# A change to a kernel

A Trainium2 kernel in Tile. Each change is traced through the code before it is run; then its result is given, and at the end why.

## The inputs

From the reference program:

~~~python
D_MODEL = 2048
BATCH = 1
SEQ = 256
DEPTH = 1
CHUNK = 64
SB_HEADS = 8
SB_HEAD_DIM = 128
SB_WIDTH = SB_HEADS * SB_HEAD_DIM
Q_BLOCK = 128
SGU_GROUPS = 8
SGU_GROUP_DIM = 128
SGU_WIDTH = SGU_GROUPS * SGU_GROUP_DIM
SGU_BLOCK = 128
N_BRANCHES = 2
IN_COLS = 3 * SB_WIDTH + 2 * SGU_WIDTH + N_BRANCHES * D_MODEL
N_GROUPS = 4
EXPERTS_PER_GROUP = 8
N_EXPERTS = N_GROUPS * EXPERTS_PER_GROUP
TOP_K_INNER = 2
D_EXPERT = 512
EXPERT_BLOCK = 128
LN_EPS = 1e-5
DEEPNORM_ALPHA = (2.0 * DEPTH) ** 0.25
DEEPNORM_BETA = (8.0 * DEPTH) ** -0.25
kernel_name = "chunk_causal_hybrid_sb_sgu_hmoe_deepnorm"
_drawn_inputs = setup_inputs
def setup_inputs(seed: int = 0) -> dict:
    key = jax.random.key(seed)
    ks = jax.random.split(key, 24)
    f32 = jnp.float32
    d = D_MODEL
    def nrm(k, shape, scale):
        return jax.random.normal(k, shape, f32) * scale
    return {
        "x": nrm(ks[0], (BATCH, SEQ, d), 1.0),
        "c": nrm(ks[1], (BATCH, d), 1.0),
        "w_ada": nrm(ks[2], (DEPTH, d, 6 * d), d ** -0.5),
        "b_ada": nrm(ks[3], (DEPTH, 6 * d), 0.01),
        "w_in": nrm(ks[4], (DEPTH, d, IN_COLS), d ** -0.5),
        "sgu_w": nrm(ks[5], (DEPTH, SGU_GROUPS, SGU_BLOCK, SGU_BLOCK), 0.5 * SGU_BLOCK ** -0.5),
        "sgu_b": 1.0 + nrm(ks[6], (DEPTH, SGU_GROUPS, SGU_BLOCK), 0.02),
        "sgu_ln_g": 1.0 + nrm(ks[7], (DEPTH, SGU_WIDTH), 0.02),
        "sgu_ln_b": nrm(ks[8], (DEPTH, SGU_WIDTH), 0.02),
        "w_proj_a": nrm(ks[9], (DEPTH, SB_WIDTH, d), SB_WIDTH ** -0.5),
        "w_proj_b": nrm(ks[10], (DEPTH, SGU_WIDTH, d), SGU_WIDTH ** -0.5),
        "w_out": nrm(ks[11], (DEPTH, d, d), DEEPNORM_BETA * d ** -0.5),
        "ln1_g": 1.0 + nrm(ks[12], (DEPTH, d), 0.02),
        "ln1_b": nrm(ks[13], (DEPTH, d), 0.02),
        "w_group": nrm(ks[14], (DEPTH, d, N_GROUPS), d ** -0.5),
        "b_group": nrm(ks[15], (DEPTH, N_GROUPS), 0.01),
        "w_router": nrm(ks[16], (DEPTH, d, N_EXPERTS), d ** -0.5),
        "b_router": nrm(ks[17], (DEPTH, N_EXPERTS), 0.01),
        "w_gate": nrm(ks[18], (DEPTH, N_EXPERTS, d, D_EXPERT), d ** -0.5),
        "w_up": nrm(ks[19], (DEPTH, N_EXPERTS, d, D_EXPERT), d ** -0.5),
        "w_down": nrm(ks[20], (DEPTH, N_EXPERTS, D_EXPERT, d), DEEPNORM_BETA * D_EXPERT ** -0.5),
        "ln2_g": 1.0 + nrm(ks[21], (DEPTH, d), 0.02),
        "ln2_b": nrm(ks[22], (DEPTH, d), 0.02),
    }
def setup_inputs(seed=0):
    import zlib
    import numpy as np
    out = dict(_drawn_inputs(seed))
    spreads = {}
    factors = {'b_ada': 4.654,
     'sgu_b': 8.0,
     'sgu_ln_g': 36.078,
     'sgu_ln_b': 36.112,
     'b_group': 64.0,
     'b_router': 19.984,
     'ln2_g': 7.489,
     'ln2_b': 7.803}
    for name, (base, spread) in spreads.items():
        noise = np.random.default_rng([zlib.crc32(name.encode()), seed]).standard_normal(out[name].shape)
        drawn = base * np.exp(spread * noise) if base else spread * noise
        out[name] = __import__('jax').numpy.asarray(drawn.astype(out[name].dtype))
    for name, factor in factors.items():
        out[name] = (out[name] * factor).astype(out[name].dtype)
    return out
~~~

## The kernel

This version passes the check below. Parts that the changes do not touch are left out, as marked.

~~~python
import math
from contextlib import ExitStack
import concourse.bass as bass
import concourse.tile as tile
from concourse import mybir
from concourse._compat import with_exitstack
F32 = mybir.dt.float32
F32R = mybir.dt.float32r
I32 = mybir.dt.int32
AF = mybir.ActivationFunctionType
ALU = mybir.AluOpType
AX = mybir.AxisListType
D = 2048
KT = 16
NT = 2
T = 256
H = 8
G = 8
NE = 32
EPS = 1e-5
ALPHA = 2.0 ** 0.25
FAR = 1000.0
NST = 4
NW = 6
NM8 = 8
NMORE = 2
ADA3 = (2, 1, 0, 0, 1, 1, 0, 1, 1, 1)
ADAM = (1, 1, 1, 1, 1, 1, 1, 1, 2, 1, 1, 1, 1, 1, 1, 1)
ADAO = (1, 1, 1, 1)
PACE0 = (2, 2, 0, 0, 0, 0, 0, 0, 0, 0)
PACE1 = (1, 1, 1, 0, 1, 1, 1, 2, 1, 0)
PACE2 = (0, 2, 2, 1, 1, 0, 1, 1, 1, 0)
# ... lines 33 to 38 stand in the diff
    nc = tc.nc
    E = mybir.EngineType
    ctx.enter_context(tc.manual_schedule(engines={E.SP, E.Pool}))
    cp = ctx.enter_context(tc.tile_pool(name="consts", bufs=1))
    wk = ctx.enter_context(tc.tile_pool(name="work", bufs=1))
    ps = ctx.enter_context(tc.tile_pool(name="psum", bufs=1, space=bass.MemoryType.PSUM))
    V, S, P, TE = nc.vector, nc.scalar, nc.gpsimd, nc.tensor
    def m8(name, dt=F32):
        return wk.tile([128, D], dt, name=name, tag="m8", bufs=NM8)
    def w8(name, dt=F32):
        return wk.tile([128, D], dt, name=name, tag="w", bufs=NW)
    def k4(name, dt=F32):
        return wk.tile([128, 1024], dt, name=name, tag="k4", bufs=1)
    def k2(name, dt=F32):
        return wk.tile([128, 512], dt, name=name, tag="k2", bufs=4)
    def k1(name, dt=F32):
        return wk.tile([128, 256], dt, name=name, tag="k1", bufs=5)
    def pa(name):
        return ps.tile([128, 512], F32, name=name, tag="pa", bufs=4)
    def pb(name):
        return ps.tile([128, 512], F32, name=name, tag="pb", bufs=4)
    def blocks(t, n=4):
        return [t[:, 512 * i:512 * (i + 1)] for i in range(n)]
    def row_bcast(v):
        return bass.AP(tensor=v.tensor, offset=v.offset, ap=[[0, 128], [1, D]])
    ring = [cp.tile([128, D], F32, name=f"ring{i}") for i in range(NST)]
    at = [0]
    def chunk(src, cond=None):
        t = ring[at[0] % len(ring)]
        at[0] += 1
        dst = t if len(src.shape) == 2 else t.rearrange("p (a b) -> p a b", a=src.shape[1])
        if cond is None:
            nc.sync.dma_start(dst, src)
        else:
            nc.sync.dma_start(dst, src, cond=cond)
        return t
    cact = cp.tile([128, KT], F32, name="cact")
    S.dma_start(cact, c_t)
    bcol = cp.tile([128, 6 * KT], F32, name="bcol")
    S.dma_start(bcol, b_adac)
    brc = cp.tile([36, 1], F32, name="brc")
    S.dma_start(brc, b_r)
    lnc = cp.tile([128, 2, G], F32, name="lnc")
    S.dma_start(lnc, sgu_ln)
    wr = cp.tile([128, KT, 36], F32, name="wr")
    S.dma_start(wr, w_r)
    l1c = cp.tile([128, 3, KT], F32, name="l1c")
    S.dma_start(l1c[:, 0:2], ln1_c)
    ones = cp.tile([128, 128], F32, name="ones")
    V.memset(ones, 1.0)
    V.memset(l1c[:, 2:3], 1.0)
    before = cp.tile([128, 128], F32, name="before")
    P.affine_select(before, ones, [[1, 128]], ALU.is_gt, 0.0, base=0, channel_multiplier=-1)
    notbefore = cp.tile([128, 128], F32, name="notbefore")
    V.tensor_scalar(notbefore, before, -1.0, 1.0, op0=ALU.mult, op1=ALU.add)
    ident = cp.tile([128, 128], F32, name="ident")
    P.affine_select(ident, ones, [[1, 128]], ALU.is_equal, 0.0, base=0, channel_multiplier=-1)
    quart = cp.tile([128, 1], F32, name="quart")
    V.memset(quart, 0.0)
    for r in range(4):
        V.memset(quart[32 * r:32 * r + 1], 1.0)
    eps = cp.tile([128, 1], F32, name="eps")
    V.memset(eps, EPS)
    desc = cp.tile([128, 8], F32, name="desc")
    P.iota(desc, pattern=[[-1, 8]], base=8, channel_multiplier=0, allow_small_or_imprecise_dtypes=True)
    slotc = cp.tile([128, 11], F32, name="slotc")
    V.memset(slotc, -1.0)
    for r in range(4):
        P.iota(slotc[32 * r:32 * r + 32, 0:1], pattern=[[0, 1]], base=0, channel_multiplier=1,
               allow_small_or_imprecise_dtypes=True)
    for h in range(2):
        P.iota(slotc[64 * h:64 * h + 64, 1 + h:9:2], pattern=[[64, 4]], base=32, channel_multiplier=1,
               allow_small_or_imprecise_dtypes=True)
        P.iota(slotc[64 * h:64 * h + 64, 9 + h:10 + h], pattern=[[0, 1]], base=0, channel_multiplier=1,
# ... lines 113 to 120 stand in the diff
    ecol = cp.tile([32, 2], F32, name="ecol")
    P.iota(ecol, pattern=[[0, 2]], base=0, channel_multiplier=1, allow_small_or_imprecise_dtypes=True)
    V.memset(erow[:, 0:1], 1e6)
    V.memset(ecol[0:1, 1:2], 1e6)
    csg = cp.tile([128, KT], F32, name="csg")
    S.activation(csg, cact, AF.Silu)
    V.tensor_scalar(bcol[:, KT:2 * KT], bcol[:, KT:2 * KT], 1.0, None, op0=ALU.add)
    V.tensor_scalar(bcol[:, 4 * KT:5 * KT], bcol[:, 4 * KT:5 * KT], 1.0, None, op0=ALU.add)
    def stats(parts, name):
        st = wk.tile([128, 4, 6], F32, name=f"st_{name}", tag="st", bufs=4)
        for i, p in enumerate(parts):
            V.bn_stats(st[:, i], p)
        return moments(st, len(parts), name)
    def moments(st, n, name):
        mv = wk.tile([128, 4], F32, name=f"mv_{name}", tag="mv", bufs=4)
        V.bn_aggr(mv[:, 0:2], st[:, :n])
# ... lines 137 to 140 left out
    def turn_x():
        X = []
        for n in range(NT):
            t = m8(f"x{n}")
            nc.sync.dma_start(t, x[n * 128:(n + 1) * 128])
            X.append(t)
        for n in range(NT):
            mv = stats(blocks(X[n]), f"x{n}")
            V.tensor_scalar(X[n], X[n], mv[:, 0:1], mv[:, 2:3], op0=ALU.subtract, op1=ALU.mult)
        for kp in range(8):
            pt = pb(f"pt{kp}")
            for k in range(2):
                for n in range(NT):
                    TE.transpose(pt[:, k * 256 + n * 128:k * 256 + (n + 1) * 128],
                                 X[n][:, (2 * kp + k) * 128:(2 * kp + k + 1) * 128], ident)
            S.copy(nT[kp // 4][:, (kp % 4) * 512:(kp % 4 + 1) * 512], pt)
    def split(w):
        wh, wl = w8("wh", F32R), w8("wl", F32R)
        S.copy(wh, w)
        V.tensor_sub(wl, w, wh)
        return wh, wl
    def split_out(dh, dl, src):
        S.copy(dh, src)
        V.tensor_sub(dl, src, dh)
    def mm3(acc, lh, ll, rh, rl, first, last):
        TE.matmul(acc, lh, rh, start=first, stop=False)
        TE.matmul(acc, lh, rl, start=False, stop=False)
        TE.matmul(acc, ll, rh, start=False, stop=last)
    big = wk.tile([128, KT * SLOTS], F32R, name="hT", tag="big", bufs=1)
    hh, hl = big[:, :2 * D], big[:, 2 * D:4 * D]
    def hT(part, kt, c0=0, c1=256):
        return part[:, kt * 256 + c0:kt * 256 + c1]
    w_at = [0]
    def in_chunk():
        i = w_at[0]
        w_at[0] += 1
        return split(chunk(w_in[i]))
    def row_part(accs, parts, kts, w, c0, first, last):
        wh, wl = parts
        for k, kt in enumerate(kts):
            s = slice(k * w + c0, k * w + c0 + 512)
# ... lines 182 to 184 left out
    def col_part(accs, parts, kts, w, c0):
        wh, wl = parts
        for t in range(4):
            for k, kt in enumerate(kts):
                s = slice(k * w + c0 + t * 128, k * w + c0 + (t + 1) * 128)
                mm3(accs[t // 2][:, (t % 2) * 256:(t % 2 + 1) * 256], wh[:, s], wl[:, s], hT(hh, kt), hT(hl, kt),
                    k == 0, kt == kts[-1])
    def col_tile(name, parts=None):
        wh, wl = parts or in_chunk()
        acc = pa(name)[:, :256]
        for kt in range(KT):
            s = slice(kt * 128, (kt + 1) * 128)
            mm3(acc, wh[:, s], wl[:, s], hT(hh, kt), hT(hl, kt), kt == 0, kt == KT - 1)
        return acc
    cols = {n: cp.tile([128, KT], F32, name=n) for n in ("sh1", "sc1", "sh2", "sc2")}
    def ada_part(v, src, k0, wd):
        pg = pb(f"pg{v}")
        comp = k2(f"comp{v}")[:, :wd]
        for i, a in enumerate(src):
            w = chunk(a)
            for k in range(D // wd):
                kt = D // wd * i + k
                col, ws = csg[:, kt:kt + 1], w[:, wd * k:wd * (k + 1)]
# ... lines 208 to 240 left out
    def in_stage(kts):
        w = D // len(kts)
        first, last = kts[0] == 0, kts[-1] == KT - 1
        for kt in kts:
# ... lines 245 to 247 left out
        for dst in (None, sut, qT, kT_, vtv):
            for g in range(2):
                c0 = g * 512 % w
# ... lines 251 to 264 left out
    gate1, gate2 = [None], [None]
# ... lines 266 to 304 left out
    def grow(extra):
        nonlocal ring
        r = at[0] % len(ring)
        ring = ring[r:] + ring[:r] + extra
        at[0] = 0
    def shrink(gone):
        nonlocal ring
        r = at[0] % len(ring)
        ring = [t for t in ring[r:] + ring[:r] if not any(t is g for g in gone)]
        at[0] = 0
# ... lines 315 to 328 left out
    nc.sync.dma_start(bsg, bass.AP(tensor=sgu_b.tensor, offset=sgu_b.offset, ap=[[0, 128], [1, 1024]]))
# ... lines 330 to 393 left out
    def head_sum(b):
        for i in range(2):
            zs, sp = tall[b][i], tall[b][2 + i]
# ... lines 397 to 419 left out
    heads.enter_context(tc.manual_schedule(engines={E.PE, E.Activation, E.DVE}))
# ... lines 421 to 441 left out
    for sg in kept:
# ... lines 443 to 446 left out
    def mT(part, kt, c0=0, c1=256):
# ... lines 448 to 458 left out
        for b, (oh, ol, sg) in enumerate(((oah, oal, sa), (obh, obl, sb))):
# ... lines 460 to 468 left out
    big = wk.tile([128, KT * SLOTS], F32, name="tl", tag="big", bufs=1)
    t_ = [big[:, n * D:(n + 1) * D] for n in range(NT)]
# ... lines 471 to 482 left out
    st1 = [wk.tile([128, 4, 6], F32, name=f"st_t{n}", tag="st", bufs=4) for n in range(NT)]
    def residual(g, n, acc):
        s = slice(g * 512, (g + 1) * 512)
        y = k2("yt")
        V.tensor_mul(y, acc, g1[:, s])
        V.scalar_tensor_tensor(t_[n][:, s], t_[n][:, s], ALPHA, y, op0=ALU.mult, op1=ALU.add)
        V.bn_stats(st1[n][:, g], t_[n][:, s])
    plT = pb("plT")[:36, :256]
    def turn(kp):
        pt = pb(f"ptr{kp}")
        for k in range(2):
            for n in range(NT):
                TE.transpose(pt[:, k * 256 + n * 128:k * 256 + (n + 1) * 128],
                             t_[n][:, (2 * kp + k) * 128:(2 * kp + k + 1) * 128], ident)
        tT = k2("tT")
        S.copy(tT, pt)
        return tT
    def route(kp, tT):
        for k in range(2):
            kt = 2 * kp + k
            TE.matmul(plT, wr[:, kt], tT[:, k * 256:(k + 1) * 256], start=kt == 0, stop=kt == KT - 1)
    c4 = cp.tile([36, 4], F32, name="c4")
    rowc = cp.tile([128, 4, 36], F32, name="rowc")
    def fold_shift():
        pr0 = pb("pr0")
        for kt in range(KT):
            TE.matmul(pr0[:36, 0:1], wr[:, kt], cols["sh2"][:, kt:kt + 1], start=kt == 0, stop=kt == KT - 1)
        V.tensor_add(c4[:, 3:4], pr0[:36, 0:1], brc)
        V.tensor_mul(wr, wr, cols["sc2"][:, :, None].to_broadcast([128, KT, 36]))
    def fold_scale():
        pr1 = pb("pr1")
        for kt in range(KT):
            TE.matmul(pr1[:36, 0:3], wr[:, kt], l1c[:, :, kt], start=kt == 0, stop=kt == KT - 1)
        V.tensor_copy(c4[:, 0:3], pr1[:36, 0:3])
        V.tensor_mul(wr, wr, l1c[:, 1, :, None].to_broadcast([128, KT, 36]))
    def fold_rows():
        prc = pb("prc")
        for i in range(4):
            TE.transpose(prc[:, i * 64:i * 64 + 36], c4[:, i:i + 1].to_broadcast([36, 128]), ident[:36, :36])
        V.tensor_copy(rowc, prc[:, :256].rearrange("p (i e) -> p i e", i=4)[:, :, :36])
    for g in range(4):
        accs = [pa(f"y{g}{n}") for n in range(NT)]
        for q in range(4):
            wh, wl = split(chunk(w_o[g * 4 + q]))
            for n in range(NT):
                for k in range(4):
                    kt = 4 * q + k
                    s = slice(k * 512, (k + 1) * 512)
                    mm3(accs[n], mT(mh, kt, n * 128, n * 128 + 128), mT(ml, kt, n * 128, n * 128 + 128),
                        wh[:, s], wl[:, s], kt == 0, kt == KT - 1)
# ... lines 533 to 542 left out
                route(kp, turn(kp))
    ctx.enter_context(tc.manual_schedule(engines={E.PE, E.Activation, E.DVE}))
    xa = [w8(f"xa{n}") for n in range(NT)]
    nh = [m8(f"nh{n}", F32R) for n in range(NT)]
    nl = [m8(f"nl{n}", F32R) for n in range(NT)]
    nst = at[0] % NST
    ring = ring[nst:] + ring[:nst]
    ring += [w8(f"ringw{i}") for i in range(4)] + [m8(f"ringm{i}") for i in range(4)]
    at[0] = 0
    def sources(e):
        return [w_gu[e, c] for c in range(8)] + [w_down[e, j * 128:(j + 1) * 128] for j in range(4)]
    def load(src, cond=None, new=()):
        t = [chunk(a, None if c in new else cond) for c, a in enumerate(src)]
        return t[:8], t[8:]
    def some(i):
        return nc.sync.value_load(cnt[:1, CS + i:CS + i + 1], min_val=0, max_val=T) > 0
# ... lines 559 to 565 stand in the diff
        c = wk.tile([128, 8], F32, name=f"sc{n}", tag=f"sc{n}")
        V.scalar_tensor_tensor(xa[n], xa[n], mv[:, 2:3], l1b, op0=ALU.mult, op1=ALU.add, accum_out=c[:, 0:1])
        V.tensor_scalar(c[:, 1:2], c[:, 0:1], -1.0 / D, None, op0=ALU.mult)
        V.scalar_tensor_tensor(c[:, 6:7], mv[:, 0:1], -1.0, mv[:, 2:3], op0=ALU.mult, op1=ALU.mult)
        sc[n] = (mv, c)
    def norm_b(n):
        c = sc[n][1]
        S.activation(nh[n], xa[n], AF.Square, bias=c[:, 1:2], accum_out=c[:, 2:3])
        S.activation(c[:, 3:4], c[:, 2:3], AF.Sqrt, bias=eps, scale=1.0 / D)
    def norm_c(n):
        mv, c = sc[n]
        V.reciprocal(c[:, 4:5], c[:, 3:4])
        V.tensor_mul(c[:, 5:6], c[:, 1:2], c[:, 4:5])
    def normed(n, dst):
        c = sc[n][1]
        S.activation(dst, xa[n], AF.Identity, bias=c[:, 5:6], scale=c[:, 4:5])
    def part(n):
        mv, c = sc[n]
        V.scalar_tensor_tensor(tmp[:, n], rowc[:, 1], c[:, 6:7], rowc[:, 0], op0=ALU.mult, op1=ALU.add)
        V.scalar_tensor_tensor(tmp[:, n], rowc[:, 2], c[:, 1:2], tmp[:, n], op0=ALU.mult, op1=ALU.add)
        V.scalar_tensor_tensor(lg[:, n], pl[:, n * 64:n * 64 + 36], mv[:, 2:3], tmp[:, n], op0=ALU.mult, op1=ALU.add)
    def rt(shape, name):
        return wk.tile([128] + shape, F32, name=name, tag=name)
    lg = rt([NT, 36], "lg")
    pp = rt([2, NT, NE], "pp")
    rw = rt([2, NT, NE], "rw")
    tmp = pp.rearrange("p a n e -> p (a n e)")[:, :NT * 36].rearrange("p (n e) -> p n e", n=NT)
# ... lines 593 to 595 left out
    mvs.append(moments(st1[1], 4, "t1"))
# ... lines 597 to 601 left out
    lT = k1("lT")
    S.copy(lT[:36], plT)
    pl = pb("pl")
    for n in range(NT):
        TE.transpose(pl[:, n * 64:n * 64 + 36], lT[:36, n * 128:(n + 1) * 128], ident[:36, :36])
    ioslot = k2("ioslot")
    P.iota(ioslot, pattern=[[1, 512]], base=0, channel_multiplier=0, allow_small_or_imprecise_dtypes=True)
    norm_b(0)
    norm_a(1, mvs[1])
    norm_b(1)
    norm_c(0)
    part(0)
    part(1)
    c = sc[0][1]
    V.tensor_scalar(t_[0], xa[0], c[:, 1:2], c[:, 4:5], op0=ALU.add, op1=ALU.mult)
    norm_c(1)
# ... lines 618 to 625 stand in the diff
    V.memset(eh[:, 2:3], 0.0)
    def first_max(vals, w, name):
        m = rt([NT, 1], name + "m")
        V.tensor_reduce(m, vals, axis=AX.X, op=ALU.max)
        oh = rt([NT, w], name + "o")
        V.tensor_tensor(oh, vals, m.to_broadcast([128, NT, w]), op=ALU.is_equal)
        V.tensor_mul(oh, oh, desc[:, None, :w].to_broadcast([128, NT, w]))
        f = rt([NT, 1], name + "f")
        V.tensor_reduce(f, oh, axis=AX.X, op=ALU.max)
        V.tensor_tensor(oh, oh, f.to_broadcast([128, NT, w]), op=ALU.is_equal)
        return m, oh
    gl = lg[:, :, 0:4]
    gm, go = first_max(gl, 4, "g")
    gob = go[:, :, :, None].to_broadcast([128, NT, 4, 8])
    el = rw[:, 0].rearrange("p n (g e) -> p n g e", g=4)
    V.tensor_mul(el, lg[:, :, 4:36].rearrange("p n (g e) -> p n g e", g=4), gob)
    ig = rt([NT, 8], "ig")
    V.tensor_reduce(ig, el.rearrange("p n g e -> p n e g"), axis=AX.X, op=ALU.add)
    m1, o1 = first_max(ig, 8, "e1")
    ig2 = rt([NT, 8], "ig2")
    V.scalar_tensor_tensor(ig2, o1, -1e30, ig, op0=ALU.mult, op1=ALU.add)
    m2, o2 = first_max(ig2, 8, "e2")
    ee = rt([2, NT, NE], "ee")
    for k, o in ((0, o1), (1, o2)):
        V.tensor_tensor(ee[:, k].rearrange("p n (g e) -> p n g e", g=4), gob,
                        o[:, :, None, :].to_broadcast([128, NT, 4, 8]), op=ALU.mult)
    V.tensor_add(eh[:, 0:2], ee[:, 0], ee[:, 1])
    pcn = pb("pcn")[:NE, :128]
    for n in range(NT):
        TE.matmul(pcn, eh[:, n], ones, start=n == 0, stop=n == NT - 1)
    cntT = k1("cntT")[:NE, :128]
    V.tensor_copy(cntT, pcn)
    pk = pb("pk")
    TE.matmul(pk[:, :96], before, eh.rearrange("p a e -> p (a e)"), start=True, stop=False, skip_group_check=True)
    TE.matmul(pk[:, 32:64], ones, eh[:, 0], start=False, stop=False, skip_group_check=True)
    TE.matmul(pk[:, :96], cntT, before[:NE, None, :NE].to_broadcast([NE, 3, NE]), start=False, stop=True,
              skip_group_check=True)
    for n in range(NT):
        TE.matmul(pk[:, 96:128], ones, eh[:, n], start=n == 0, stop=n == NT - 1, skip_group_check=True)
    ge = rt([NT, 4], "ge")
    V.tensor_tensor(ge, gl, gm.to_broadcast([128, NT, 4]), op=ALU.subtract)
    S.activation(ge, ge, AF.Exp)
    w2 = rt([NT, 1], "w2")
    V.tensor_sub(w2, m2, m1)
    S.activation(w2, w2, AF.Exp)
    for n in range(NT):
        S.activation(xa[n], xa[n], AF.Copy, scale=ALPHA)
    pos = pk[:, :64].rearrange("p (n e) -> p n e", n=NT)
    for k in range(2):
        V.tensor_mul(pp[:, k], ee[:, k], pos)
    p2 = rt([2, NT], "p2")
    V.tensor_reduce(p2, pp, axis=AX.X, op=ALU.add)
    hot = k4("hot", F32R)
    for n in range(NT):
        ht = k2("ht")
# ... lines 681 to 696 stand in the diff
    V.scalar_tensor_tensor(kc[:, 0:1], cntT[:, 0:1], float(NE), ecol[:, 1:2], op0=ALU.mult, op1=ALU.subtract)
    V.tensor_tensor(srt[:, 0], pk[:NE, 64:96], ident[:NE, :NE], op=ALU.mult)
    V.tensor_scalar(kr, kr, kc[:, 0:1], None, op0=ALU.is_gt)
    V.tensor_reduce(kc[:, 2:3], srt[:, 0], axis=AX.X, op=ALU.add)
    V.tensor_reduce(kc[:, 1:2], kr, axis=AX.X, op=ALU.add)
    for j, v in ((1, kc[:, 2:3]), (0, cntT[:, 0:1]), (2, ecol[:, 0:1])):
        V.tensor_scalar(srt[:, j], place, kc[:, 1:2], v, op0=ALU.is_equal, op1=ALU.mult)
# ... lines 704 to 712 stand in the diff
        for n in range(NT):
            TE.matmul(pg, nh[n][:, s], hot[:, n * 512:(n + 1) * 512], start=n == 0, stop=False)
            TE.matmul(pg, nl[n][:, s], hot[:, n * 512:(n + 1) * 512], start=False, stop=n == NT - 1)
        if kt % 2:
            V.tensor_scalar(xs[:, kt, :512], pg, cols["sc2"][:, kt:kt + 1], cols["sh2"][:, kt:kt + 1], op0=ALU.mult,
                            op1=ALU.add)
        else:
            S.activation(xs[:, kt, :512], pg, AF.Identity, bias=cols["sh2"][:, kt:kt + 1],
                         scale=cols["sc2"][:, kt:kt + 1])
    rwe = k2("rwe")
    rwT = k2("rwT")
    def weights():
        pg_ = rt([NT, 1], "pgrp")
        V.tensor_reduce(pg_, ge, axis=AX.X, op=ALU.add)
        V.reciprocal(pg_, pg_)
        w1 = rt([NT, 1], "w1")
        V.tensor_scalar(w1, w2, 1.0, None, op0=ALU.add)
# ... lines 730 to 732 left out
        V.tensor_mul(pp[:, 0], ee[:, 0], w1.to_broadcast([128, NT, NE]))
        V.tensor_mul(pp[:, 1], ee[:, 1], w2.to_broadcast([128, NT, NE]))
        V.tensor_add(rw[:, 1], pp[:, 0], pp[:, 1])
        far = rt([NT, NE], "far")
        V.tensor_scalar(far, eh[:, 0:2], -FAR, FAR, op0=ALU.mult, op1=ALU.add)
        V.tensor_tensor(far, far, first[:, None, :].to_broadcast([128, NT, NE]), op=ALU.subtract)
        V.tensor_tensor(rw[:, 0], pos, far, op=ALU.add)
    def weights_turned():
        prt = pb("prt")
        for a in range(2):
            for n in range(NT):
                TE.transpose(prt[:32, a * 256 + n * 128:a * 256 + (n + 1) * 128], rw[:, a, n], ident)
        V.tensor_copy(rwe[:32], prt[:32, :])
        pro = pb("pro")
        TE.matmul(pro[:32], srt[:, 3], rwe[:32], start=True, stop=True)
        V.tensor_copy(rwT[:32], pro[:32, :])
    misc, y4 = m8("misc"), m8("y4")
    g64 = misc[:, :1024].rearrange("p (b c) -> p b c", b=2)
    xnb = [misc[:, 1024 + 512 * i:1536 + 512 * i].rearrange("p (k s) -> p k s", k=KT) for i in range(2)]
    ring[8:8] = [m8(f"ringl{i}") for i in range(2)]
    at[0] = 0
    def gate2_halves():
        for b in range(2):
            for h in range(2):
                j = 2 * b + h
                for r in range(2):
                    S.copy(g64[64 * h + 32 * r:64 * h + 32 * r + 32, b], gate2[0][32 * j:32 * j + 32, :])
    P.memset(y4, 0.0)
    xw = k4("xw").rearrange("p (k s) -> p k s", k=KT)
    def slot_rows(psl, col, sl=None):
        sl = k1("sl") if sl is None else sl
# ... lines 764 to 838 stand in the diff
        if rep == 128:
            lhs = lhs.to_broadcast([32, 128])
        else:
            t = k1("selt")[:32, :128]
            V.tensor_copy(t.rearrange("p (e s) -> p e s", s=rep), lhs[:, :, None].to_broadcast([32, c1 - c0, rep]))
            lhs = t
        TE.matmul(psl, lhs, rwT[:32], start=True, stop=True)
# ... lines 846 to 910 stand in the diff
                s = xa[n][:, 512 * b:512 * (b + 1)]
# ... lines 912 to 957 stand in the diff
    V.scalar_tensor_tensor(mv[:, 1], m12[:, 0], 1.0 / D, nsh, op0=ALU.mult, op1=ALU.add)
    V.tensor_scalar(mv[:, 0], m12[:, 0], 1.0 / D, None, op0=ALU.mult)
    V.tensor_mul(mv[:, 1], mv[:, 1], mv[:, 1])
    V.scalar_tensor_tensor(mv[:, 2], m12[:, 1], 1.0 / D, mv[:, 1], op0=ALU.mult, op1=ALU.subtract)
    S.activation(mv[:, 3], mv[:, 2], AF.Sqrt, bias=eps)
    for n in range(NT):
        for b in range(4):
            t = xa[n][:, 512 * b:512 * (b + 1)]
            V.scalar_tensor_tensor(t, t, mv[:, 0, n:n + 1], l2g[b], op0=ALU.subtract, op1=ALU.mult)
            if n == 0 and b == 0:
                V.reciprocal(mv[:, 3], mv[:, 3])
            V.scalar_tensor_tensor(t, t, mv[:, 3, n:n + 1], l2b[b], op0=ALU.mult, op1=ALU.add)
            if b % 2:
                nc.sync.dma_start(out[n * 128:(n + 1) * 128, 512 * b - 512:512 * (b + 1)],
                                  xa[n][:, 512 * b - 512:512 * (b + 1)])
def _lay(i):
# ... lines 974 to 977 left out
    def turned(c0, n):
        return w[:, c0:c0 + n * 128].reshape(16, 128, n, 128).transpose(2, 1, 0, 3).reshape(n, 128, 2048)
    def rows(m, c0, n):
        return m[:, c0:c0 + n * 512].reshape(4, 4, 128, n, 512).transpose(3, 0, 2, 1, 4).reshape(n * 4, 128, 2048)
# ... lines 982 to 984 left out
    first = np.stack([rows(w, c, 1) for c in (4096, 4608, 3072, 3584, 0, 512, 1024, 1536, 2048, 2560)], 1)[1:]
# ... lines 986 to 989 left out
    gu = np.stack([a("w_gate")[0], a("w_up")[0]], 2)
    gu = gu.reshape(32, 8, 2, 128, 2, 512).transpose(0, 1, 3, 2, 4, 5).reshape(32, 8, 128, 2048)
# ... lines 992 to 996 left out
    arrays = dict(
        x=a("x")[0], c_t=a("c")[0].reshape(16, 128).T, w_ada1=wa1, w_ada2=wa2, b_ada=a("b_ada")[0],
        b_adac=a("b_ada")[0].reshape(96, 128).T, w_in=w_in,
        sgu_wt=a("sgu_w")[0].transpose(2, 0, 1), sgu_b=a("sgu_b")[0],
        sgu_ln=np.stack([a("sgu_ln_g")[0], a("sgu_ln_b")[0]]).reshape(2, 8, 128).transpose(2, 0, 1),
        w_pr=pr, w_o=rows(a("w_out")[0], 0, 4), w_r=w_r,
        b_r=np.concatenate([a("b_group")[0], a("b_router")[0]])[:, None], w_gu=gu, w_down=a("w_down")[0],
        ln1_c=np.stack([a("ln1_b")[0].reshape(16, 128), a("ln1_g")[0].reshape(16, 128)]).transpose(2, 0, 1),
        ln1_g=a("ln1_g")[0], ln1_b=a("ln1_b")[0], ln2_g=a("ln2_g")[0], ln2_b=a("ln2_b")[0])
    return {n: np.ascontiguousarray(v) for n, v in arrays.items()}
def kernel(**inputs):
# ... lines 1008 to 1011 left out
    args = [nc.dram_tensor(n, v.shape, mybir.dt.from_np(v.dtype), kind="ExternalInput").ap()
            for n, v in arrays.items()]
    args.append(nc.dram_tensor("out_0", (256, 2048), F32, kind="ExternalOutput").ap())
# ... lines 1015 to 1018 left out
~~~

## The check

Each version is built for the chip and then run in the instruction-level simulator with its race detector on. The run must end, and the outputs must be finite and agree with the reference within bounds. A version can fail by a data race, a semaphore race, a deadlock, NaN or inf, wrong values, a read of memory that it has not written, or a refusal by the build. The simulator fills memory that was never written with NaN and refuses most reads of bytes that still belong to an earlier tile. Tile gives a tile its slot at its first write; tiles of one tag take their slots in the order in which the code first writes them, while other ready work may be reordered; a deadlock over slots is found when the kernel is built.

## Change 1, to the kernel above

~~~diff
--- before.py
+++ after.py
@@ -33,6 +33,7 @@
 PACE3 = (1, 1, 2, 0, 2, 0, 1, 1, 1, 0)
 HEADA = (1,) * 8
 SLOTS = 512 + 64
+WIDE = range(2, 26, 4)
 @with_exitstack
 def trunk_kernel(ctx, tc, x, c_t, w_ada1, w_ada2, b_ada, b_adac, w_in, sgu_wt, sgu_b, sgu_ln, w_pr, w_o, w_r, b_r,
                  w_gu, w_down, ln1_c, ln1_g, ln1_b, ln2_g, ln2_b, out):
@@ -113,8 +114,9 @@
                allow_small_or_imprecise_dtypes=True)
     place = cp.tile([32, NE], F32, name="place")
     V.memset(place[:, 0:1], NE - 1.0)
-    for c0, c1, st, base in ((1, 17, 2, 8), (2, 18, 2, 0), (17, 32, 1, 16)):
-        P.iota(place[:, c0:c1:st], pattern=[[1, (c1 - c0) // st]], base=base, channel_multiplier=0,
+    for c0, c1, st, base, by in ((1, 2, 1, 6, 1), (2, 26, 4, 0, 1), (3, 27, 4, 7, 3), (4, 27, 4, 8, 3), (5, 27, 4, 9, 3),
+                                 (26, 32, 1, 25, 1)):
+        P.iota(place[:, c0:c1:st], pattern=[[by, (c1 - c0 + st - 1) // st]], base=base, channel_multiplier=0,
                allow_small_or_imprecise_dtypes=True)
     erow = cp.tile([32, NE], F32, name="erow")
     P.iota(erow, pattern=[[1, NE]], base=0, channel_multiplier=0, allow_small_or_imprecise_dtypes=True)
@@ -559,7 +561,9 @@
     def load_place(i):
         e = nc.sync.value_load(cnt[:1, ES + i:ES + i + 1], min_val=0, max_val=NE - 1)
         return load([a.rearrange("a p c -> (a p) c") for a in sources(bass.ds(e, 1))], some(i), (8, 9) if i == 1 else ())
-    first_weights = load(sources(0))
+    w0 = sources(0)
+    first_weights = load(w0[7::-1] + w0[8:])
+    first_weights = first_weights[0][::-1], first_weights[1]
     sc = [None, None]
     def norm_a(n, mv):
         V.scalar_tensor_tensor(xa[n], t_[n], mv[:, 0:1], l1g, op0=ALU.subtract, op1=ALU.mult)
@@ -618,8 +622,6 @@
     normed(0, nh[0])
     normed(1, nh[1])
     normed(1, t_[1])
-    for n in range(NT):
-        P.tensor_sub(nl[n], t_[n], nh[n])
     for n in range(NT):
         V.scalar_tensor_tensor(lg[:, n], lg[:, n], sc[n][1][:, 4:5], rowc[:, 3], op0=ALU.mult, op1=ALU.add)
     eh = rt([3, NE], "eh")
@@ -681,16 +683,10 @@
         V.tensor_scalar(ht, ioslot, p2[:, 0, n:n + 1], None, op0=ALU.is_equal)
         V.scalar_tensor_tensor(hot[:, n * 512:(n + 1) * 512], ioslot, p2[:, 1, n:n + 1], ht, op0=ALU.is_equal,
                                op1=ALU.add)
-    cnt = cp.tile([128, 5 * NE + 1], I32, name="cnt")
-    CS, FS, ES = 2 * NE + 1, 3 * NE + 1, 4 * NE + 1
-    V.tensor_copy(cnt[:, :NE], pk[:, 96:128])
-    V.tensor_copy(cnt[:, NE + 1:CS], pk[:, 64:96])
+    cnt = cp.tile([128, 5 * NE + 7], I32, name="cnt")
+    CS, FS, ES, LS, AS, VM, WS = 0, NE, 2 * NE, 3 * NE, 4 * NE, 5 * NE, 5 * NE + 1
     first = rt([NE], "first")
     V.tensor_copy(first, pk[:, 64:96])
-    mc = rt([1], "mc")
-    V.tensor_reduce(mc, pk[:, 96:128], axis=AX.X, op=ALU.max)
-    V.scalar_tensor_tensor(mc, pk[:, 96:97], 64.0, mc, op0=ALU.add, op1=ALU.max)
-    V.tensor_copy(cnt[:, NE:NE + 1], mc)
     kr, kc = bcol[:32, :NE], bcol[:32, NE:NE + 4]
     srt = notbefore[:32].rearrange("p (a e) -> p a e", a=4)
     V.scalar_tensor_tensor(kr, pk[:NE, 96:128], float(NE), erow, op0=ALU.mult, op1=ALU.subtract)
@@ -704,9 +700,23 @@
     V.tensor_scalar(srt[:, 3], place, kc[:, 1:2], None, op0=ALU.is_equal)
     psrt = pb("psrt")
     TE.matmul(psrt[:, :96], ones[:NE], srt[:, 0:3].rearrange("p a e -> p (a e)"), start=True, stop=True)
-    V.tensor_copy(cnt[:, CS:], psrt[:, :96])
-    xs = wk.tile([128, KT, SLOTS], F32, name="xs", tag="big", bufs=1)
-    P.memset(xs[:, :, 512:], 0.0)
+    V.tensor_copy(cnt[:, :3 * NE], psrt[:, :96])
+    V.tensor_scalar(cnt[:, WS:WS + 6], psrt[:, NE + 2:NE + 26:4], 32.0, 512.0, op0=ALU.add, op1=ALU.min)
+    xs = big.rearrange("p (k s) -> p k s", k=KT)
+    def low(i):
+        for n in range(NT):
+            s = slice(512 * i, 512 * (i + 1))
+            V.tensor_sub(nl[n][:, s], t_[n][:, s], nh[n][:, s])
+    def left_over():
+        lv = pp[:, 0]
+        V.tensor_scalar(lv[:, 0], cnt[:, CS:CS + NE], 32.0, None, op0=ALU.is_gt)
+        V.memset(lv[:, 0, 2:26:4], 0.0)
+        V.tensor_scalar(lv[:, 1], cnt[:, CS:CS + NE], 96.0, None, op0=ALU.is_gt)
+        V.tensor_copy(cnt[:, LS:LS + NE], lv[:, 0])
+        V.tensor_add(lv[:, 1], lv[:, 1], lv[:, 0])
+        V.tensor_copy(cnt[:, AS:AS + NE], lv[:, 1])
+        V.tensor_reduce(lv[:, 0, 0:1], lv[:, 1], axis=AX.X, op=ALU.max)
+        V.tensor_copy(cnt[:, VM:VM + 1], lv[:, 0, 0:1])
     def gather(kt):
         pg = pb("pgat")
         s = slice(kt * 128, (kt + 1) * 128)
@@ -764,75 +774,69 @@
         V.tensor_scalar(sl, psl[:, :256], slotc[:, col:col + 1], None, op0=ALU.is_equal)
         V.tensor_mul(sl, sl, psl[:, 256:])
         return sl
-    def add_rows(sl, y, done=None):
+    def add_rows(sl, y):
         for n in range(NT):
             for j in range(4):
                 po = pb("po")
                 TE.matmul(po, sl(j)[:, n * 128:(n + 1) * 128], y(j), start=True, stop=True)
                 s = xa[n][:, 512 * j:512 * (j + 1)]
                 V.tensor_add(s, s, po)
-                if done:
-                    done(n, j, s)
-    def expert(gu, dn, narrow=None, wide=None, before_c=None, own=None):
-        if wide:
-            pw = pa("pguw")
-        if narrow:
-            pn = pa("pgun")
-        for c in range(8):
-            w = gu[c].rearrange("p (k a f) -> p k a f", k=2, a=2)
+    def act(p, w, own=None):
+        sg, hb, hbT = [own[:, 256 * i:256 * (i + 1)] for i in range(3)] if own is not None else \
+            (k1("sg"), k1("hb"), k1("hbT"))
+        S.activation(sg[:, :w], p[:, :w], AF.Silu)
+        V.tensor_mul(hb[:, :w], sg[:, :w], p[:, w:2 * w])
+        pt = pa("ptr")
+        for i in range(w // 128):
+            TE.transpose(pt[:, i * 128:(i + 1) * 128], hb[:, i * 128:(i + 1) * 128], ident)
+        S.copy(hbT[:, :w], pt[:, :w])
+        return hbT
+    def gate_up(gu, c, k):
+        return gu[c].rearrange("p (k a f) -> p k a f", k=2, a=2)[:, k]
+    def narrow(gu, dn, rows, el, order=range(8), before_c=None, between=None):
+        pn = pa("pgun")
+        for i, c in enumerate(order):
             if before_c:
-                before_c(c)
+                before_c(i)
             for k in range(2):
                 kt = 2 * c + k
-                st, sp = kt == 0, kt == KT - 1
-                if narrow:
-                    for j in range(4):
-                        TE.matmul(pn[32 * j:32 * j + 32, :256].rearrange("p (a f) -> p a f", a=2), narrow[0][:, kt],
-                                  w[:, k, :, 128 * j:128 * (j + 1)], start=st, stop=sp)
-                if wide:
-                    for j in range(2):
-                        TE.matmul(pw[64 * j:64 * j + 64, :].rearrange("p (a f) -> p a f", a=2), xw[:, kt],
-                                  w[:, k, :, 256 * j:256 * (j + 1)], start=st, stop=sp)
-        def act(p, w):
-            sg, hb, hbT = [own[0][:, 256 * i:256 * (i + 1)] for i in range(3)] if own else \
-                (k1("sg"), k1("hb"), k1("hbT"))
-            S.activation(sg[:, :w], p[:, :w], AF.Silu)
-            V.tensor_mul(hb[:, :w], sg[:, :w], p[:, w:2 * w])
-            pt = pa("ptr")
-            for i in range(w // 128):
-                TE.transpose(pt[:, i * 128:(i + 1) * 128], hb[:, i * 128:(i + 1) * 128], ident)
-            S.copy(hbT[:, :w], pt[:, :w])
-            return hbT
-        if narrow:
-            hn = act(pn, 128)
-            pdn = pa("pdn")
-        if wide:
-            hw = act(pw, 256)
-            pdw = [pa(f"pdw{b}") for b in range(2)]
-        def down(j, n):
-            return dn[j][:, 512 * n:512 * (n + 1)]
+                w = gate_up(gu, c, k)
+                for j in range(4):
+                    TE.matmul(pn[32 * j:32 * j + 32, :256].rearrange("p (a f) -> p a f", a=2), rows[:, kt],
+                              w[:, :, 128 * j:128 * (j + 1)], start=i + k == 0, stop=i + k == 8)
+        hn = act(pn, 128)
+        pdn = pa("pdn")
         for j in range(4):
-            if narrow:
-                for n in range(4):
-                    TE.matmul(pdn[32 * n:32 * n + 32, :], hn[:, 32 * j:32 * j + 32], down(j, n), start=j == 0, stop=j == 3)
-            if wide:
-                l = hw[:, (j % 2) * 128 + 64 * (j // 2):(j % 2) * 128 + 64 * (j // 2) + 64]
-                for n in range(4):
-                    TE.matmul(pdw[n // 2][64 * (n % 2):64 * (n % 2) + 64, :], l, down(j, n), start=j == 0, stop=j == 3)
-        if narrow:
-            el = narrow[1]
             for n in range(4):
-                V.tensor_mul(y4[32 * el:32 * el + 32, 512 * n:512 * (n + 1)], pdn[32 * n:32 * n + 32, :],
-                             gate2[0][32 * n:32 * n + 32, :])
-        if wide:
-            ys = []
-            for b in range(2):
-                y = own[1][:, 512 * b:512 * (b + 1)] if own else k2("yw")
-                V.tensor_mul(y, pdw[b], g64[:, b])
-                ys.append(y)
-            psl = wide[0]()
-            sl = [slot_rows(psl, wide[1] + h, own and own[0][:, 1024 + 256 * h:1280 + 256 * h]) for h in range(2)]
-            add_rows(lambda j: sl[j % 2], lambda j: ys[j // 2])
+                TE.matmul(pdn[32 * n:32 * n + 32, :], hn[:, 32 * j:32 * j + 32], dn[j][:, 512 * n:512 * (n + 1)],
+                          start=j == 0, stop=j == 3)
+        if between:
+            between()
+        for n in range(4):
+            V.tensor_mul(y4[32 * el:32 * el + 32, 512 * n:512 * (n + 1)], pdn[32 * n:32 * n + 32, :],
+                         gate2[0][32 * n:32 * n + 32, :])
+    def wide(gu, dn, rows, col, own=None):
+        psl = rows()
+        sl = [slot_rows(psl, col + h, own and own[0][:, 1024 + 256 * h:1280 + 256 * h]) for h in range(2)]
+        pw = pa("pguw")
+        for kt in range(KT):
+            w = gate_up(gu, kt // 2, kt % 2)
+            for j in range(2):
+                TE.matmul(pw[64 * j:64 * j + 64, :].rearrange("p (a f) -> p a f", a=2), xw[:, kt],
+                          w[:, :, 256 * j:256 * (j + 1)], start=kt == 0, stop=kt == KT - 1)
+        hw = act(pw, 256, own and own[0])
+        pdw = [pb(f"pdw{b}") for b in range(2)]
+        for j in range(4):
+            l = hw[:, (j % 2) * 128 + 64 * (j // 2):(j % 2) * 128 + 64 * (j // 2) + 64]
+            for n in range(4):
+                TE.matmul(pdw[n // 2][64 * (n % 2):64 * (n % 2) + 64, :], l, dn[j][:, 512 * n:512 * (n + 1)],
+                          start=j == 0, stop=j == 3)
+        ys = []
+        for b in range(2):
+            y = own[1][:, 512 * b:512 * (b + 1)] if own else k2("yw")
+            V.tensor_mul(y, pdw[b], g64[:, b])
+            ys.append(y)
+        add_rows(lambda j: sl[j % 2], lambda j: ys[j // 2])
     def sel_rows(c0, c1, rep):
         psl = pb("psl")
         lhs = ident[:32, c0:c1]
@@ -846,65 +850,70 @@
         return psl
     def rows0(c):
         if c == 0:
-            gather(0)
-            gather(1)
+            low(3)
+            gather(15)
+            gather(14)
+            low(2)
+        if c in (1, 2):
+            low(2 - c)
+        if c == 3:
+            P.memset(xs[:, :, 512:], 0.0)
         if c < 7:
-            gather(2 * c + 2)
-            gather(2 * c + 3)
+            gather(13 - 2 * c)
+            gather(12 - 2 * c)
         if c == 2:
             weights()
         if c == 5:
             weights_turned()
-    def leftovers(vm):
-        r, own = ring[2:], ring[:2]
-        def rest(e, t, rows, i):
-            off = 32 + 64 * i
-            f = nc.vector.value_load(cnt[:1, bass.ds(e + NE + 1, 1)], min_val=0, max_val=512 - off - 1)
-            V.tensor_copy(xw, xs[:, :, bass.ds(f + off, 64)])
-            expert(t[:8], t[8:], None, (rows, 1 + 2 * i), own=own)
-        with tc.If(vm > 96):
-            v0 = nc.values_load(cnt[:1, 0:1], min_val=0, max_val=T)
-            with tc.If(v0 > 32):
-                for t, src in zip(r, sources(0)):
-                    nc.sync.dma_start(t, src)
-                rest(0, r, lambda: sel_rows(0, 1, 128), 0)
-            with tc.For_i(0, NE, 1) as e:
-                ve = nc.values_load(cnt[:1, bass.ds(e, 1)], min_val=0, max_val=T)
-                with tc.If(ve > 96):
-                    for t, src in zip(r, sources(bass.ds(e, 1))):
-                        nc.sync.dma_start(t, src.rearrange("a p c -> (a p) c"))
-                    rc = wk.tile([128, 2, NT], F32, name="rc", tag="rc")
-                    V.tensor_copy(rc, rw[:, :, :, bass.ds(e, 1)].rearrange("p a n e -> p a (n e)"))
-                    def rows():
-                        psl = pb("pslf")
-                        for n in range(NT):
-                            for a in range(2):
-                                TE.transpose(psl[:, a * 256 + n * 128:a * 256 + (n + 1) * 128],
-                                             rc[:, a, n:n + 1].to_broadcast([128, 128]), ident)
-                        return psl
-                    rest(e, r, rows, 1)
-                    with tc.If(ve > 160):
-                        rest(e, r, rows, 2)
-                        with tc.If(ve > 224):
-                            rest(e, r, rows, 3)
-            for n in range(NT):
-                for b in range(4):
-                    s = xa[n][:, 512 * b:512 * (b + 1)]
-                    V.tensor_reduce(s12[:, 0, n, b:b + 1], s, axis=AX.X, op=ALU.add)
-                    squares(n, b, s, pb("sq"))
-    expert(*first_weights, (xs[:, :, :32], 0), before_c=rows0)
+        if c == 6:
+            left_over()
+    def leftovers():
+        r, own = ring, (y4, misc[:, 1024:])
+        with tc.For_i(0, NE, 1) as i:
+            va = nc.values_load(cnt[:1, bass.ds(i + AS, 1)], min_val=0, max_val=2)
+            with tc.If(va > 0):
+                es = nc.sync.value_load(cnt[:1, bass.ds(i + ES, 1)], min_val=0, max_val=NE - 1)
+                for t, src in zip(r, sources(bass.ds(es, 1))):
+                    nc.sync.dma_start(t, src.rearrange("a p c -> (a p) c"))
+                ev = nc.vector.value_load(cnt[:1, bass.ds(i + ES, 1)], min_val=0, max_val=NE - 1)
+                rc = wk.tile([128, 2, NT], F32, name="rc", tag="rc")
+                V.tensor_copy(rc, rw[:, :, :, bass.ds(ev, 1)].rearrange("p a n e -> p a (n e)"))
+                def rows():
+                    psl = pb("pslf")
+                    for n in range(NT):
+                        for a in range(2):
+                            TE.transpose(psl[:, a * 256 + n * 128:a * 256 + (n + 1) * 128],
+                                         rc[:, a, n:n + 1].to_broadcast([128, 128]), ident)
+                    return psl
+                def rest(j):
+                    off = 32 + 64 * j
+                    f = nc.vector.value_load(cnt[:1, bass.ds(i + FS, 1)], min_val=0, max_val=512 - off - 1)
+                    V.tensor_copy(xw, xs[:, :, bass.ds(f + off, 64)])
+                    wide(r[:8], r[8:], rows, 1 + 2 * j, own=own)
+                vl = nc.values_load(cnt[:1, bass.ds(i + LS, 1)], min_val=0, max_val=1)
+                with tc.If(vl > 0):
+                    rest(0)
+                vc = nc.values_load(cnt[:1, bass.ds(i + CS, 1)], min_val=0, max_val=T)
+                with tc.If(vc > 96):
+                    rest(1)
+                    with tc.If(vc > 160):
+                        rest(2)
+                        with tc.If(vc > 224):
+                            rest(3)
+        for n in range(NT):
+            for b in range(4):
+                s = xa[n][:, 512 * b:512 * (b + 1)]
+                V.tensor_reduce(s12[:, 0, n, b:b + 1], s, axis=AX.X, op=ALU.add)
+                squares(n, b, s, pb("sq"))
+    narrow(*first_weights, xs[:, :, :32], 0, order=range(7, -1, -1), before_c=rows0)
     gate2_halves()
-    l2r = wr.rearrange("p k e -> p (k e)")[:8, :512]
-    S.dma_start(l2r[0:4], ln2_g.rearrange("(r c) -> r c", r=4))
-    S.dma_start(l2r[4:8], ln2_b.rearrange("(r c) -> r c", r=4))
     s12 = bcol[:, 40:56].rearrange("p (a n b) -> p a n b", a=2, n=NT)
     nsh = bcol[:, 56:58]
     for n in range(NT):
         V.tensor_scalar(nsh[:, n:n + 1], sc[n][1][:, 1:2], ALPHA, None, op0=ALU.mult)
     def squares(n, b, s, to):
         S.activation(to, s, AF.Square, bias=nsh[:, n:n + 1], accum_out=s12[:, 1, n, b:b + 1])
-    def add_four(q):
-        sl = slot_rows(sel_rows(4 * q, 4 * q + 4, 32), 0)
+    def add_four(sl):
         for n in range(NT):
             for b in range(4):
                 po = pb("po")
@@ -912,46 +921,49 @@
                 TE.matmul(po, sl[:, n * 128:(n + 1) * 128], y4[:, 512 * b:512 * (b + 1)], start=True, stop=True)
                 V.scalar_tensor_tensor(s, po, 1.0, s, op0=ALU.mult, op1=ALU.add, accum_out=s12[:, 0, n, b:b + 1])
                 squares(n, b, s, po)
-    for i in range(1, NE):
-        q, el = i // 4, i % 4
+    ENG = (E.PE, E.Activation, E.DVE)
+    def at_place(i, sl=None):
         gu, dn = load_place(i)
         f = nc.gpsimd.value_load(cnt[:1, FS + i:FS + i + 1], min_val=0, max_val=512)
         P.tensor_copy(xnb[i % 2], xs[:, :, bass.ds(f, 32)])
-        narrow = (xnb[i % 2], el)
-        v = nc.values_load(cnt[:1, CS + i:CS + i + 1], engines=(E.PE, E.Activation, E.DVE), min_val=0, max_val=T)
-        if el == 0:
-            vq = v
-        def rows_from(r):
-            f = nc.vector.value_load(cnt[:1, FS + i:FS + i + 1], min_val=0, max_val=512 - r - 1)
-            V.tensor_copy(xw, xs[:, :, bass.ds(f + r, 64)])
-        def its_rows():
-            return sel_rows(i, i + 1, 128)
-        with tc.If(v > 32) as many:
-            with tc.If(v > 64) as most:
-                rows_from(32)
-                expert(gu, dn, narrow, (its_rows, 1))
-            with most.Else():
-                rows_from(0)
-                V.memset(y4[32 * el:32 * el + 32], 0.0)
-                expert(gu, dn, None, (its_rows, 9))
-        with many.Else():
-            with tc.If(v > 0):
-                expert(gu, dn, narrow)
-        if i == 3:
-            add_four(0)
-        elif el == 3:
-            with tc.If(vq > 0):
-                add_four(q)
-    vm = nc.values_load(cnt[:1, NE:NE + 1], min_val=0, max_val=T + 64)
+        if i not in WIDE:
+            narrow(gu, dn, xnb[i % 2], i % 4)
+            return
+        f = nc.gpsimd.value_load(cnt[:1, WS + i // 4:WS + i // 4 + 1], min_val=32, max_val=512)
+        P.tensor_copy(xw, xs[:, :, bass.ds(f, 64)])
+        v = nc.values_load(cnt[:1, CS + i:CS + i + 1], engines=ENG, min_val=0, max_val=T)
+        def more_rows():
+            with tc.If(v > 32):
+                wide(gu, dn, lambda: sel_rows(i, i + 1, 128), 1)
+        narrow(gu, dn, xnb[i % 2], i % 4, between=more_rows)
+    def group(q):
+        for i in range(max(1, 4 * q), 4 * q + 3):
+            at_place(i)
+        sl = slot_rows(sel_rows(4 * q, 4 * q + 4, 32), 0)
+        at_place(4 * q + 3)
+        add_four(sl)
+    l2 = []
+    def load_l2():
+        nonlocal ring
+        for v in (ln2_g, ln2_b):
+            l2.append(chunk(row_bcast(v)))
+        r = at[0] % len(ring)
+        ring = ring[r:] + ring[:r - 2]
+        at[0] = 0
+    for q in range(8):
+        if q == 7:
+            load_l2()
+        if q < 6:
+            group(q)
+            continue
+        v = nc.values_load(cnt[:1, CS + 4 * q:CS + 4 * q + 1], min_val=0, max_val=T)
+        with tc.If(v > 0, label=f"four{q}"):
+            group(q)
+    vm = nc.values_load(cnt[:1, VM:VM + 1], min_val=0, max_val=2)
     S.activation(dummy, eps, AF.Sqrt)
-    leftovers(vm)
-    def l2_rows(pool, r):
-        p = [pool("l2") for b in range(4)]
-        for b in range(4):
-            TE.matmul(p[b], ident[:8, r + b:r + b + 1].to_broadcast([8, 128]), l2r, start=True, stop=True)
-        return p
-    l2g = l2_rows(pa, 0)
-    l2b = l2_rows(pb, 4)
+    with tc.If(vm > 0, label="left"):
+        leftovers()
+    l2g, l2b = [blocks(t) for t in l2]
     m12 = bcol[:, 58:62].rearrange("p (a n) -> p a n", a=2)
     V.tensor_reduce(m12, s12, axis=AX.X, op=ALU.add)
     mv = bcol[:, 64:72].rearrange("p (a n) -> p a n", a=4)
~~~

### Trace

1. The diff, hunk by hunk.
   - `WIDE = range(2, 26, 4)`: places 2, 6, 10, 14, 18, 22.
   - `place`: new iota slices over columns 1..31.
   - `first_weights`: the gate/up chunks of expert 0 are loaded in reverse order; the list is turned back afterwards.
   - `P.tensor_sub(nl[n], t_[n], nh[n])` is removed, so `nl` (tag m8) loses its early write on Pool.
   - `cnt`: new layout, 167 columns; the `mc` maximum goes.
   - `xs` becomes a view of `big` (tile `tl`) in place of a new tile; its pad memset moves. `low` writes `nl` on DVE; `left_over` is new.
   - `expert` splits into `act`, `narrow` and `wide`; `pdw` moves from pa to pb; `own` is now `y4` and part of `misc`.
   - `rows0`: `low`, `gather` in falling order, the pad memset, `left_over`.
   - `leftovers`: loops over places.
   - The main loop: `at_place`, `group`, `load_l2`; the LN2 rows come through ring tiles.

2. Is `place` still a permutation of ranks? Column 0 holds 31 and column 1 holds 6. Columns 2..22 step 4 are (24+3)//4 = 6 entries, 0..5. Columns 3..23 are 7, 10, ..., 22; columns 4..24 are 8, ..., 23; columns 5..25 are 9, ..., 24; columns 26..31 are 25..30. Every rank 0..31 occurs once. Group 6 starts at place 24 with rank 23, above the other three of its group, so the condition on its first place covers them. Closed.

3. Does the `cnt` layout agree? `cnt[:, :3 * NE]` takes counts, firsts and expert ids from `psrt`, matching CS=0, FS=32, ES=64. WS=161 holds six entries, min(first+32, 512), and 512+64 = 576 = SLOTS, so the window stays in bounds. LS, AS and VM are written by `left_over` at c=6, before their loads. Closed.

4. Does `gather` into `xs` overwrite `t_` still needed? `xs[:, kt, :512]` starts at column 576·kt, while `t_` occupies columns 0..4095. First trip: `low(3)`, `gather(15)` at 8640, `gather(14)`, `low(2)`, `gather(13)`, `gather(12)`. Then `low(1)` at c=1 and `low(0)` at c=2, with gathers down to kt 8 (column 4608). At c=3 the pad memset reaches column 512, after all four `low` calls in code order on the same tile, which Tile tracks. `gather(7)` begins at 4032, after the last read of `t_`. The last trip, c=6, writes kt 1 and 0 before narrow uses chunk 0. As for `nl`, `gather(15)` reads columns 1920..2047 and `low(3)` writes 1536..2047. By bytes this is right.

5. Accumulation flags in `narrow`: `start=i + k == 0` holds only at i=0, k=0; `stop=i + k == 8` only at i=7, k=1. Each j owns its own 32-partition quadrant, and the Trainium skill's PSUM page says `first_mm` clears bits in the bank over the quadrants written. Closed.

6. Which write now takes each slot of tag m8? `NM8 = 8`. At this stage the tag's tiles are `nh` ×2, `nl` ×2, `ringm` ×4, then `misc`, `y4` and `ringl` ×2. A tile gets its slot at its first write, in the code order of first writes.
   - `first_weights = load(...)` loads 12 chunks into the 12-tile ring (4 ring, 4 `ringw`, 4 `ringm`): four m8 slots.
   - `normed(0, nh[0])` and `normed(1, nh[1])`: two more, six in all.
   - Formerly `P.tensor_sub(nl[n], ...)` followed, making eight. `y4` was then ninth and waited for a release after the gathers, which needed nothing from `y4`.
   - Now that write is gone. Before the call `narrow(*first_weights, ...)` stands the unchanged `P.memset(y4, 0.0)`: `y4` takes the seventh slot.
   - `low(3)` runs inside `rows0(0)`, in that call. With n=0, `V.tensor_sub(nl[0]...)` takes the eighth slot. With n=1, `nl[1]` is the ninth.

7. Which of the eight can be released before `nl[1]` is written?
   - `nh[0]` and `nh[1]` are read by `gather(15)` through `gather(0)`. Each gather runs `TE.matmul(pg, nl[n][:, s], ...)` for n=1, so it needs `nl[1]`; PE is under `manual_schedule`, so its order stays as coded.
   - `nl[0]` is read by the same gathers.
   - `ringm0..3` are ring tiles written again for places 1 onward and read by expert 0's matmuls, which come after the first gathers.
   - `y4` is read by `add_four` and written by every `narrow`, up to the end.
   None is free. `nl[1]` waits for a slot whose release waits for `gather(0)`, which waits for `nl[1]`: a cycle.

8. Could the order differ? `misc` is first written in `gate2_halves()` after narrow 0, and `ringl` in `load_place(1)`, so neither comes earlier. Could `y4`'s memset slip behind `nl`? Pool is under `manual_schedule` and first writes of one tag follow code order; the memset stands before the call. Could `nl` have another early write? The printed text has only `low`; the omitted lines do not belong to the change. Do older m8 tiles matter? Any still alive would only reduce the eight slots. The cycle stands on every schedule.

9. The remaining places, briefly. The k1 tag in `wide`: two `sl` plus sg, hb and hbT make five of five, and narrow's three are finished by then; the group's own `sl` begins after place 4q+2, so it does not collide. The pa tag: `pdn` is held across `between`, while pguw and ptr use the other slots. The pb tag: psl is finished before `pdw`, leaving two slots for `po`. `xw` shares the k4 slot with `hot`, whose last read is `gather(0)`, before place 2. A skipped conditional load leaves older finite weights in permanent ring tiles, and an empty expert has no matching slot, so it contributes zero.

10. Weighing: the index maps, accumulation flags, PSUM tags and the `big` overlay close. The m8 tag does not: moving the first write of `nl` behind `P.memset(y4, 0.0)` leaves nine tiles for eight slots, none releasable before the ninth is written. This is met when the kernel is built, ahead of any value or race. The forecast is that the build finds a deadlock over slots.

Verdict before the run: it deadlocks (chance of passing: 6 in 100).

### Result

The version deadlocked.

~~~text
DeadlockException: Deadlock detected!
Tile nl1_6352 (needed by I-6539, InstTensorTensor from kernel.py::709) is waiting for a slot of tag 'm8' of pool 'work' (bufs=8); all of that tag's slots are held by nh0_6349, nh1_6350, nl0_6351, ringm0_6357, ringm1_6358, ringm2_6359, ringm3_6360, y4_6532.
If the tiles on a line above must be live at the same time, raise bufs= for their tag or give some of them another tag.
  line 1027, in kernel: with tile.TileContext(nc) as tc:
~~~

## Trying a fix

Steps 6 and 7 found it: nl1_6352, needed by I-6539, is the ninth m8 tile for bufs=8, and y4_6532 holds the seventh slot through `P.memset(y4, 0.0)`. That memset can go: `narrow` fills all four quadrants of `y4` before `add_four` first reads them.

~~~diff
--- before.py
+++ after.py
@@ -768,5 +768,4 @@
                 for r in range(2):
                     S.copy(g64[64 * h + 32 * r:64 * h + 32 * r + 32, b], gate2[0][32 * j:32 * j + 32, :])
-    P.memset(y4, 0.0)
     xw = k4("xw").rearrange("p (k s) -> p k s", k=KT)
     def slot_rows(psl, col, sl=None):
~~~

Both `nl` tiles now make eight with `nh` and `ringm`. After `gather(0)` four slots come free for `y4`, `misc` and the two `ringl`. Places 0 to 3 run `narrow` unconditionally and write every quadrant of `y4` over 2048 columns, so no NaN is read. The remaining risk is a second fault behind this one, in the conditional groups, `leftovers` or the slots of k1 and pb; their counts close on paper. Chance of passing: 76 in 100.

The patched version passed the check.

In first-write order `y4` had taken the seventh slot and `nl0` the eighth, as step 6 says; the eight holders are the same. The run confirms that without the early memset the slots of `m8` suffice, and the check met no second fault; it ran in the simulator, not on a chip. The patch cures the fault and adds no order. It gives up a zero fill that the change had made needless, since `narrow` for places 0 to 3 stands under no condition. A memset in `rows0` after `gather(0)` would be another place.

## Why change 1 failed

A tile takes its slot at its first write, tiles of one tag in code order, as the note on the check states. A write moved later can therefore let a long-lived tile of its tag in first. Before the change the subtraction on Pool stood ahead of the memset, so `nl` had its slots and `y4` waited for tiles whose release needed nothing from `y4`.

On a chip. The build stops while the instructions are being ordered, so no program exists and nothing reaches a chip.

The trace in hindsight. Steps 6 and 7 decided it. Step 6 is false where it gives `normed(0, nh[0])` and `normed(1, nh[1])` as the first writes of `nh`: `norm_b(0)` and `norm_b(1)` write `nh[n]` earlier, as the output of `AF.Square`. Those writes still stand after the load and before the memset of `y4`, so the count of six holds.

Step 8 rests on left-out lines when it takes `low` for the only early write of `nl`. The message bears it out: at kernel.py::709, the subtraction in `low`, `nl1` still has no slot and `y4` holds one.

To carry over. When a change reorders the first writes of a tag, list them in code order and check that each tile finds a slot that is free or can be released without that tile being written.
